# A change to a kernel

A Trainium2 kernel in Tile for eight cores. Each change is traced through the code before it is run; then its result is given, and at the end why.

## The inputs

From the reference program:

~~~python
D_MODEL = 2048
BATCH = 1
SEQ = 512
DEPTH = 1
CHUNK = 64
PLE_DIM = 256
D_MIX = D_MODEL
RET_WIDTH = D_MIX // 2
DIFF_WIDTH = D_MIX - RET_WIDTH
RET_HEADS = 8
RET_DV = RET_WIDTH // RET_HEADS
RET_DK = RET_DV // 2
DIFF_HEADS = 8
DIFF_DV = DIFF_WIDTH // DIFF_HEADS
DIFF_DH = DIFF_DV // 2
Q_BLOCK = 128
ROPE_BASE = 10000.0
EPS = 1e-6
RET_Q_COLS = RET_HEADS * RET_DK
RET_K_COLS = RET_HEADS * RET_DK
RET_V_COLS = RET_WIDTH
RET_G_COLS = RET_WIDTH
DIFF_Q_COLS = DIFF_HEADS * 2 * DIFF_DH
DIFF_K_COLS = DIFF_HEADS * 2 * DIFF_DH
DIFF_V_COLS = DIFF_WIDTH
DIFF_G_COLS = DIFF_WIDTH
D_IN = RET_Q_COLS + RET_K_COLS + RET_V_COLS + RET_G_COLS + DIFF_Q_COLS + DIFF_K_COLS + DIFF_V_COLS + DIFF_G_COLS
kernel_name = 'hybrid_retention_diffattn_layer'
F32 = jnp.float32
_first_inputs = setup_float32
_narrow_inputs = setup_float32
~~~

The reference program's inputs, by name, type and shape, before any split over the cores:

~~~text
x: bfloat16 [1, 512, 2048]
p: bfloat16 [1, 1, 512, 256]
attn_norm: bfloat16 [1, 2048]
w_in: bfloat16 [1, 2048, 7168]
ret_gn: bfloat16 [1, 1024]
diff_qn: bfloat16 [1, 64]
diff_kn: bfloat16 [1, 64]
diff_lq1: bfloat16 [1, 64]
diff_lk1: bfloat16 [1, 64]
diff_lq2: bfloat16 [1, 64]
diff_lk2: bfloat16 [1, 64]
diff_subln: bfloat16 [1, 128]
w_out: bfloat16 [1, 2048, 2048]
ple_norm: bfloat16 [1, 2048]
w_ple_gate: bfloat16 [1, 2048, 2048]
w_ple_proj: bfloat16 [1, 256, 2048]
~~~

## The kernel

This version passes the check below. Lines that stand in the diff are not repeated here, as marked.

~~~python
import math
import numpy as np
import ml_dtypes
import concourse.bass as bass
from concourse import mybir
F32 = mybir.dt.float32
BF = mybir.dt.bfloat16
AF = mybir.ActivationFunctionType
OP = mybir.AluOpType
AX = mybir.AxisListType
P = 128
S = 512
D = 2048
NT = S // P
NK = D // P
EPS = 1e-6
LAM_INIT = 0.8 - 0.6 * math.exp(-0.3 * 0)
NEG = -1.0e30
# ... lines 19 to 27 stand in the diff
    rotk = np.zeros((128, 128), np.float32)
    for a in range(64):
        selq[a, a] = 1.0
        selk[64 + a, a] = 1.0
    for a in range(32):
        rotq[a + 32, a] = -1.0
# ... lines 34 to 48 stand in the diff
    j = np.arange(128)[:, None]
    i = np.arange(512)[None, :]
    dist = np.abs(i - j)
    keep = (j // 64) <= (i // 64)
    for h in range(8):
        lg = np.log1p(-np.exp2(-5.0 - h))
        out[h] = np.where(keep, np.exp(dist * lg), 0.0) * (64.0 ** -0.5)
    return out.astype(np.float32).astype(ml_dtypes.bfloat16)
I32 = mybir.dt.int32
KAPPA = 2.0 ** -40
SS_MAX = 2.0 ** 48
LAM_MAX = 2.0 ** 52
EXP_MAX = 88.0
def _rsqrt(nc, pool, x, n, tag):
    sh = pool.tile([P, n], I32, name=tag + "s")
    nc.vector.tensor_scalar(sh[:], x.bitcast(I32), 1, None, OP.logical_shift_right)
# ... lines 65 to 75 stand in the diff
    x = ins["x"][0]
    w_in = ins["w_in"][0]
    w_out = ins["w_out"][0]
# ... lines 79 to 94 stand in the diff
        nc.scalar.dma_start(out=vecs[0:16, :], in_=ins["attn_norm"][0].rearrange("(k p) -> k p", p=P))
        groups = [(0, 2), (2, 2), (4, 4), (8, 4), (12, 4)]
        xs_t, w1_t = [], []
        for gi, (k0, nk) in enumerate(groups):
            xs_t.append(cp.tile([P, NT, nk * P], BF, name=f"xin{gi}"))
            w1_t.append(cp.tile([P, nk, 3, P], BF, name=f"w1_{gi}"))
        def load_x(gi):
            k0, nk = groups[gi]
            nc.sync.dma_start(
                out=xs_t[gi][:], in_=x[:, k0 * P:(k0 + nk) * P].rearrange("(t p) c -> p t c", p=P))
        load_x(0)
        pid = nc.sync.partition_id()
        gpid = nc.gpsimd.partition_id()
        w_seg = w_in.rearrange("(k p) (s c) -> p k s c", p=P, s=7)
        def load_w1(gi):
            k0, nk = groups[gi]
            for j in range(3):
                nc.sync.dma_start(out=w1_t[gi][:, :, j, :], in_=w_seg[:, k0:k0 + nk, 3 + j, bass.ds(pid * P, P)])
        load_w1(0)
# ... lines 114 to 130 stand in the diff
            in_=w_out.rearrange("(q p) c -> p q c", p=P)[:, :, bass.ds(pid * 256, 256)])
# ... lines 132 to 145 stand in the diff
            out=vecs[18:20, :], in_=ins["ple_norm"][0, bass.ds(gpid * 256, 256)].rearrange("(k p) -> k p", p=P))
        for c in range(2):
            nc.gpsimd.dma_start(out=vecs[20:21, c * 64:(c + 1) * 64], in_=ins["diff_qn"][:, :])
            nc.gpsimd.dma_start(out=vecs[21:22, c * 64:(c + 1) * 64], in_=ins["diff_kn"][:, :])
# ... lines 150 to 199 stand in the diff
        nc.vector.tensor_copy(gcol[:, 21:22], gps2[:, 21:22])
        vtok = cp.tile([P, NT], F32, name="vtok")
        nc.vector.reduce_sum(vtok[:], ssp[:], AX.X)
        nc.vector.tensor_scalar(vtok[:], vtok[:], 1.0 / D, EPS, OP.mult, OP.add)
        rs = cp.tile([P, NT], F32, name="rs")
        nc.scalar.activation(rs[:], vtok[:], AF.Sqrt)
        nc.vector.reciprocal(rs[:], rs[:])
        rs2 = cp.tile([P, NT], F32, name="rs2")
        nc.vector.tensor_tensor(rs2[:], rs[:], rs[:], OP.mult)
        rsh = cp.tile([P, NT], F32, name="rsh")
        nc.vector.tensor_scalar(rsh[:], rs[:], 0.5, None, OP.mult)
        epsv = cp.tile([P, NT], F32, name="epsv")
        nc.vector.tensor_scalar(epsv[:], vtok[:], EPS, None, OP.mult)
# ... lines 213 to 218 stand in the diff
        kss = cp.tile([P, NT, 2], F32, name="kss")
        kr = cp.tile([P, NT, 2], F32, name="kr")
        kt = cp.tile([P, NT, 2, 64], BF, name="kt")
        for hf in range(2):
            nc.scalar.activation(ksq[:, 2 * hf:2 * hf + 2, :, :].rearrange("p t a c -> p t (a c)"),
                                 a_kv[hf][:, :, 0, :], AF.Square)
        nc.vector.reduce_sum(kss[:], ksq[:], AX.X)
        nc.vector.tensor_tensor(kss[:], kss[:], epsv64[:], OP.add)
        nc.scalar.activation(kr[:], kss[:], AF.Sqrt, scale=1.0 / 64)
# ... lines 228 to 294 stand in the diff
                                     scale=qr[:, t, c:c + 1], accum_out=l2[:, c:c + 1])
                e2.append(e)
# ... lines 297 to 455 stand in the diff
~~~

## The check

Each version is built for the chip and then run in the instruction-level simulator with its race detector on. The run must end, and the outputs must be finite and agree with the reference within bounds. A version can fail by a data race, a semaphore race, a deadlock, NaN or inf, wrong values, a read of memory that it has not written, or a refusal by the build. The simulator fills memory that was never written with NaN and refuses most reads of bytes that still belong to an earlier tile. Tile gives a tile its slot at its first write; tiles of one tag take their slots in the order in which the code first writes them, while other ready work may be reordered; a deadlock over slots is found when the kernel is built.

## Change 1, to the kernel above

~~~diff
--- before.py
+++ after.py
@@ -19,9 +19,7 @@
 GROUPS = [list(range(8))]
 def input_shard_spec():
     return {}
-def _const_pack():
-    i = np.arange(128)
-    blockones = (i[:, None] // 64 == i[None, :] // 64).astype(np.float32)
+def _rope_pack():
     selq = np.zeros((128, 128), np.float32)
     rotq = np.zeros((128, 128), np.float32)
     selk = np.zeros((128, 128), np.float32)
@@ -34,15 +32,11 @@
         rotq[a, a + 32] = 1.0
         rotk[64 + a + 32, a] = -1.0
         rotk[64 + a, a + 32] = 1.0
-    mlhs = np.zeros((128, 128), np.float32)
-    mlhs[0, 0:64] = 1.0
-    mrhs = np.zeros((128, 64), np.float32)
-    mrhs[0, :] = NEG
     inv_freq = 10000.0 ** (-np.arange(32, dtype=np.float64) / 32)
     ang = np.arange(S, dtype=np.float64)[None, :] * inv_freq[:, None]
     cos = np.tile(np.cos(ang), (4, 1)).astype(np.float32)
     sin = np.tile(np.sin(ang), (4, 1)).astype(np.float32)
-    pack = np.concatenate([blockones, selq, rotq, selk, rotk, mlhs, mrhs, cos, sin], axis=1)
+    pack = np.concatenate([selq, rotq, selk, rotk, cos, sin], axis=1)
     return pack.astype(ml_dtypes.bfloat16)
 def _decay_pack():
     out = np.zeros((8, 128, 512), np.float64)
@@ -65,11 +59,23 @@
     y = pool.tile([P, n], F32, name=tag + "y")
     nc.vector.tensor_scalar(y[:].bitcast(I32), sh[:], -1.0, 1597463007.0, OP.mult, OP.add)
     t = pool.tile([P, n], F32, name=tag + "t")
-    for _ in range(3):
+    for _ in range(2):
         nc.vector.tensor_tensor(t[:], x, y[:], OP.mult)
         nc.vector.scalar_tensor_tensor(t[:], t[:], -0.5, y[:], OP.mult, OP.mult)
         nc.vector.scalar_tensor_tensor(y[:], t[:], 1.5, y[:], OP.add, OP.mult)
     return y
+class _Fill:
+    def __init__(self):
+        self.queue = []
+        self.done = 0
+    def add(self, gen):
+        self.queue.append(gen)
+    def to(self, cycles):
+        while self.done < cycles and self.queue:
+            try:
+                self.done += next(self.queue[0])
+            except StopIteration:
+                self.queue.pop(0)
 def kernel(tc, ins, outs):
     nc = tc.nc
     out = outs[0][0]
@@ -79,16 +85,26 @@
     w_g = ins["w_ple_gate"][0]
     w_p = ins["w_ple_proj"][0]
     p_in = ins["p"][0, 0]
-    consts_d = nc.inline_tensor(_const_pack(), name="kpack")
+    rope_d = nc.inline_tensor(_rope_pack(), name="krope")
     ident_d = nc.inline_tensor(np.eye(128, dtype=np.float32).astype(ml_dtypes.bfloat16), name="kident")
     decay_d = nc.inline_tensor(_decay_pack(), name="kdecay")
+    def after(inst, earlier):
+        tc.add_manual_dep(inst.ins, earlier.ins.name,
+                          mybir.DependencyInfo(mybir.DependencyClass.NoSync, mybir.DependencyReason.DATA),
+                          reason="issue order")
+        return inst
     from contextlib import ExitStack
     with ExitStack() as es:
         cp = es.enter_context(tc.sbuf_pool(name="const", bufs=1))
         wk = es.enter_context(tc.sbuf_pool(name="work", bufs=2))
         acc = es.enter_context(tc.psum_pool(name="acc", bufs=4))
-        xtp = es.enter_context(tc.psum_pool(name="xtp", bufs=2))
-        scp = es.enter_context(tc.psum_pool(name="scp", bufs=2))
+        scp = es.enter_context(tc.psum_pool(name="scp", bufs=4))
+        mall = [cp.tile([P, 8, 2, P], BF, name=f"mall{t}") for t in range(NT)]
+        hall = [cp.tile([P, 8, 258], BF, name=f"hall{t}") for t in range(NT)]
+        oall = [cp.tile([P, 8, 256], BF, name=f"oall{t}") for t in range(NT)]
+        cc = es.enter_context(tc.collective(
+            replica_groups=GROUPS, shared_outs=[t_[:] for t_ in (*mall, *hall, *oall)], sems=12))
+        es.enter_context(tc.manual_schedule(engines={mybir.EngineType.PE}))
         ident = cp.tile([P, P], BF, name="ident")
         nc.scalar.dma_start(out=ident[:], in_=ident_d[:, :])
         vecs = cp.tile([22, P], BF, name="vecs")
@@ -114,17 +130,20 @@
         for gi in range(1, len(groups)):
             load_x(gi)
             load_w1(gi)
-        pack = cp.tile([P, 6 * 128 + 64 + 1024], BF, name="pack")
-        nc.sync.dma_start(out=pack[:], in_=consts_d[:, :])
-        wqk = cp.tile([P, NK, 2, 64], BF, name="wqk")
+        wv = [cp.tile([P, 8, P], BF, name=f"wv{i}") for i in range(2)]
+        for i in range(2):
+            nc.sync.dma_start(out=wv[i][:], in_=w_seg[:, 8 * i:8 * i + 8, 1, bass.ds(pid * P, P)])
+        rope = cp.tile([P, 512 + 1024], BF, name="rope")
+        wqk = [cp.tile([P, 8, 2, 64], BF, name=f"wqk{i}") for i in range(2)]
         w_qk = w_in[:, 0:1024].rearrange("(k p) (s c) -> p k s c", p=P, s=2)
-        for j in range(2):
-            nc.sync.dma_start(out=wqk[:, :, j, :], in_=w_qk[:, :, j, bass.ds(pid * 64, 64)])
-        wv = cp.tile([P, NK, P], BF, name="wv")
-        nc.sync.dma_start(out=wv[:], in_=w_seg[:, :, 1, bass.ds(pid * P, P)])
-        wgt = cp.tile([P, NK, 2, P], BF, name="wgt")
-        nc.sync.dma_start(out=wgt[:, :, 0, :], in_=w_seg[:, :, 2, bass.ds(pid * P, P)])
-        nc.sync.dma_start(out=wgt[:, :, 1, :], in_=w_seg[:, :, 6, bass.ds(pid * P, P)])
+        for i in range(2):
+            for j in range(2):
+                nc.sync.dma_start(out=wqk[i][:, :, j, :], in_=w_qk[:, 8 * i:8 * i + 8, j, bass.ds(pid * 64, 64)])
+        nc.sync.dma_start(out=rope[:], in_=rope_d[:, :])
+        wgt = [cp.tile([P, 8, 2, P], BF, name=f"wgt{i}") for i in range(2)]
+        for i in range(2):
+            for j, seg in enumerate((2, 6)):
+                nc.sync.dma_start(out=wgt[i][:, :, j, :], in_=w_seg[:, 8 * i:8 * i + 8, seg, bass.ds(pid * P, P)])
         wo = cp.tile([P, 2, 8, 256], BF, name="wo")
         nc.sync.dma_start(
             out=wo[:].rearrange("p a r c -> p (a r) c"),
@@ -132,14 +151,29 @@
         xcol = cp.tile([P, NT, 256], BF, name="xcol")
         nc.sync.dma_start(
             out=xcol[:], in_=x.rearrange("(t p) c -> p t c", p=P)[:, :, bass.ds(pid * 256, 256)])
-        wg = cp.tile([P, NK, 256], BF, name="wg")
-        nc.sync.dma_start(
-            out=wg[:], in_=w_g.rearrange("(q p) c -> p q c", p=P)[:, :, bass.ds(pid * 256, 256)])
         wpj = cp.tile([P, 2, 256], BF, name="wpj")
         nc.sync.dma_start(
             out=wpj[:], in_=w_p.rearrange("(q p) c -> p q c", p=P)[:, :, bass.ds(pid * 256, 256)])
         pin = cp.tile([P, NT, 256], BF, name="pin")
         nc.sync.dma_start(out=pin[:], in_=p_in.rearrange("(t p) c -> p t c", p=P))
+        wg = cp.tile([P, NK, 256], BF, name="wg")
+        nc.sync.dma_start(
+            out=wg[:], in_=w_g.rearrange("(q p) c -> p q c", p=P)[:, :, bass.ds(pid * 256, 256)])
+        junkw = cp.tile([P, S], BF, name="junkw")
+        nc.vector.memset(junkw[:], 0.0)
+        ones2 = cp.tile([P, 2], BF, name="ones2")
+        nc.gpsimd.memset(ones2[:], 0.0)
+        nc.gpsimd.memset(ones2[0:64, 0:1], 1.0)
+        nc.gpsimd.memset(ones2[64:128, 1:2], 1.0)
+        mlhs = cp.tile([P, P], BF, name="mlhs")
+        nc.gpsimd.memset(mlhs[:], 0.0)
+        nc.gpsimd.memset(mlhs[0:1, 0:64], 1.0)
+        mrhs = cp.tile([P, 64], BF, name="mrhs")
+        nc.gpsimd.memset(mrhs[:], 0.0)
+        nc.gpsimd.memset(mrhs[0:1, :], NEG)
+        qz = [cp.tile([P, S], BF, name=f"qz{c}") for c in range(2)]
+        nc.gpsimd.memset(qz[0][64:128, :], 0.0)
+        nc.gpsimd.memset(qz[1][0:64, :], 0.0)
         nc.gpsimd.dma_start(out=vecs[16:17, :], in_=ins["ret_gn"][:, bass.ds(gpid * P, P)])
         nc.gpsimd.dma_start(out=vecs[17:18, :], in_=ins["diff_subln"][:, :])
         nc.gpsimd.dma_start(
@@ -150,50 +184,56 @@
         lq = cp.tile([P, 4, 64], BF, name="lq")
         for n, key in enumerate(["diff_lq1", "diff_lq2", "diff_lk1", "diff_lk2"]):
             nc.gpsimd.dma_start(out=lq[:, n, :], in_=ins[key][0:1, :].broadcast_to([P, 64]))
-        blockones = pack[:, 0:128]
-        selq = pack[:, 128:256]
-        rotq = pack[:, 256:384]
-        selk = pack[:, 384:512]
-        rotk = pack[:, 512:640]
-        mlhs = pack[:, 640:768]
-        mrhs = pack[:, 768:832]
-        cosT = pack[:, 832:1344]
-        sinT = pack[:, 1344:1856]
+        selq = rope[:, 0:128]
+        rotq = rope[:, 128:256]
+        selk = rope[:, 256:384]
+        rotk = rope[:, 384:512]
+        cosT = rope[:, 512:1024]
+        sinT = rope[:, 1024:1536]
         decay = cp.tile([P, 512], BF, name="decay")
         nc.gpsimd.dma_start(out=decay[:], in_=decay_d[bass.ds(gpid, 1), :, :].rearrange("a p c -> p (a c)"))
-        onesbf = cp.tile([P, P], BF, name="onesbf")
-        nc.gpsimd.memset(onesbf[:], 1.0)
-        qz = [cp.tile([P, S], BF, name=f"qz{c}") for c in range(2)]
-        nc.gpsimd.memset(qz[0][:], 0.0)
-        nc.gpsimd.memset(qz[1][:], 0.0)
+        warm = acc.tile([P, S], F32, name="acc")
+        for _ in range(6):
+            nc.tensor.matmul(warm[:], junkw[:, 0:P], junkw[:], start=True, stop=True)
         gcol = cp.tile([P, 22], F32, name="gcol")
-        gps = xtp.tile([P, 16], BF, name="xt")
+        gps = scp.tile([P, 16], BF, name="sc")
         nc.tensor.transpose(gps[:], vecs[0:16, :], ident[0:16, 0:16])
         nc.vector.tensor_copy(gcol[:, 0:16], gps[:])
         ssp = cp.tile([P, NT, len(groups)], F32, name="ssp")
         xT = [cp.tile([P, S], BF, name=f"xT{k}") for k in range(NK)]
         a_q = acc.tile([P, S], F32, name="acc")
         a_kv = [acc.tile([P, 2, 2, P], F32, name="acc") for _ in range(2)]
-        for gi, (k0, nk) in enumerate(groups):
-            xg = xs_t[gi]
-            for kk in range(nk):
-                k = k0 + kk
-                ps = xtp.tile([P, S], BF, name="xt")
+        where = {k0 + kk: (gi, kk) for gi, (k0, nk) in enumerate(groups) for kk in range(nk)}
+        def transpose_x(k):
+            gi, kk = where[k]
+            ps = scp.tile([P, S], BF, name="sc")
+            for t in range(NT):
+                nc.tensor.transpose(ps[:, t * P:(t + 1) * P], xs_t[gi][:, t, kk * P:(kk + 1) * P], ident[:])
+            if k % 4 == 3:
+                nc.scalar.activation(xT[k][:], ps[:], AF.Copy, scale=gcol[:, k:k + 1])
+            else:
+                nc.vector.tensor_scalar(xT[k][:], ps[:], gcol[:, k:k + 1], None, OP.mult)
+            if kk == groups[gi][1] - 1:
                 for t in range(NT):
-                    nc.tensor.transpose(ps[:, t * P:(t + 1) * P], xg[:, t, kk * P:(kk + 1) * P], ident[:])
-                nc.vector.tensor_scalar(xT[k][:], ps[:], gcol[:, k:k + 1], None, OP.mult)
-                w = w1_t[gi]
-                nc.tensor.matmul(a_q[:], w[:, kk, 0, :], xT[k][:], start=(k == 0), stop=(k == NK - 1))
-                for t in range(NT):
-                    nc.tensor.matmul(a_kv[t // 2][:, t % 2, :, :].rearrange("p a c -> p (a c)"),
-                                     xT[k][:, t * P:(t + 1) * P],
-                                     w[:, kk, 1:3, :].rearrange("p a c -> p (a c)"),
-                                     start=(k == 0 and t % 2 == 0), stop=(k == NK - 1 and t % 2 == 1))
+                    junk = wk.tile([P, 512], BF, name="junk")
+                    nc.scalar.activation(junk[:, 0:groups[gi][1] * P], xs_t[gi][:, t, :], AF.Square,
+                                         accum_out=ssp[:, t, gi:gi + 1])
+        def project1(k):
+            gi, kk = where[k]
+            w = w1_t[gi]
+            nc.tensor.matmul(a_q[:], w[:, kk, 0, :], xT[k][:], start=(k == 0), stop=(k == NK - 1))
             for t in range(NT):
-                junk = wk.tile([P, 512], BF, name="junk")
-                nc.scalar.activation(junk[:, 0:nk * P], xg[:, t, :], AF.Square,
-                                     accum_out=ssp[:, t, gi:gi + 1])
-        gps2 = xtp.tile([P, 22], BF, name="xt")
+                nc.tensor.matmul(a_kv[t // 2][:, t % 2, :, :].rearrange("p a c -> p (a c)"),
+                                 xT[k][:, t * P:(t + 1) * P],
+                                 w[:, kk, 1:3, :].rearrange("p a c -> p (a c)"),
+                                 start=(k == 0 and t % 2 == 0), stop=(k == NK - 1 and t % 2 == 1))
+        transpose_x(0)
+        transpose_x(1)
+        for k in range(NK):
+            if k + 2 < NK:
+                transpose_x(k + 2)
+            project1(k)
+        gps2 = scp.tile([P, 22], BF, name="sc")
         nc.tensor.transpose(gps2[:], vecs[0:22, :], ident[0:22, 0:22])
         nc.vector.tensor_copy(gcol[:, 16:20], gps2[:, 16:20])
         nc.vector.tensor_scalar(gcol[:, 20:21], gps2[:, 20:21], 64.0 ** -0.5, None, OP.mult)
@@ -213,6 +253,45 @@
         epsv64 = cp.tile([P, NT, 2], F32, name="epsv64")
         for c in range(2):
             nc.vector.tensor_scalar(epsv64[:, :, c], vtok[:], 64 * EPS, None, OP.mult)
+        fill = _Fill()
+        a_rv = acc.tile([P, NT, P], F32, name="acc")
+        rv = cp.tile([P, NT, P], BF, name="rv")
+        def proj_rv():
+            for k in range(NK):
+                for t in range(NT):
+                    nc.tensor.matmul(a_rv[:, t, :], xT[k][:, t * P:(t + 1) * P], wv[k // 8][:, k % 8, :],
+                                     start=(k == 0 and t == 0), stop=(k == NK - 1 and t == NT - 1))
+                yield 512
+            for t in range(NT):
+                nc.scalar.activation(rv[:, t, :], a_rv[:, t, :], AF.Copy, scale=rs2[:, t:t + 1])
+            yield 0
+        rA = cp.tile([P, S], BF, name="rA")
+        rB = cp.tile([P, S], BF, name="rB")
+        def proj_rqk():
+            a_r = acc.tile([P, S], F32, name="acc")
+            for k in range(NK):
+                nc.tensor.matmul(a_r[:], wqk[k // 8][:, k % 8, :, :].rearrange("p a c -> p (a c)"), xT[k][:],
+                                 start=(k == 0), stop=(k == NK - 1))
+                yield 512
+            nc.vector.tensor_tensor(rA[:], a_r[:], cosT, OP.mult)
+            nc.vector.tensor_tensor(rB[:], a_r[:], sinT, OP.mult)
+            yield 0
+        u = [cp.tile([P, 2, P], BF, name=f"u{t}") for t in range(NT)]
+        def proj_g(t):
+            ag = acc.tile([P, 2, P], F32, name="acc")
+            for k in range(NK):
+                nc.tensor.matmul(ag[:].rearrange("p a c -> p (a c)"), xT[k][:, t * P:(t + 1) * P],
+                                 wgt[k // 8][:, k % 8, :, :].rearrange("p a c -> p (a c)"),
+                                 start=(k == 0), stop=(k == NK - 1))
+                yield 256
+            th = wk.tile([P, 2, P], BF, name="th")
+            nc.scalar.activation(th[:], ag[:], AF.Tanh, scale=rsh[:, t:t + 1])
+            nc.vector.scalar_tensor_tensor(u[t][:], th[:], 1.0, ag[:], OP.add, OP.mult)
+            yield 0
+        fill.add(proj_rv())
+        fill.add(proj_rqk())
+        for t in range(NT):
+            fill.add(proj_g(t))
         dv = cp.tile([P, NT, P], BF, name="dv")
         kn = cp.tile([P, S], BF, name="kn")
         ksq = cp.tile([P, NT, 2, 64], F32, name="ksq")
@@ -228,67 +307,62 @@
         nc.vector.reciprocal(kr[:], kr[:])
         for hf in range(2):
             sl = slice(2 * hf, 2 * hf + 2)
-            nc.vector.tensor_tensor(
+            last_kt = nc.vector.tensor_tensor(
                 kt[:, sl, :, :], a_kv[hf][:, :, 0, :].rearrange("p t (a c) -> p t a c", a=2),
                 kr[:, sl, :].unsqueeze(3).broadcast_to([P, 2, 2, 64]), OP.mult)
+        qsq = cp.tile([P, S], BF, name="qsq")
+        nc.scalar.activation(qsq[:], a_q[:], AF.Square)
+        for c in range(2):
+            r = slice(64 * c, 64 * c + 64)
+            if c == 0:
+                nc.vector.tensor_scalar(qz[c][r, :], a_q[r, :], gcol[r, 20:21], None, OP.mult)
+            else:
+                nc.scalar.activation(qz[c][r, :], a_q[r, :], AF.Copy, scale=gcol[r, 20:21])
         for t in range(NT):
             nc.scalar.activation(dv[:, t, :], a_kv[t // 2][:, t % 2, 1, :], AF.Copy, scale=rs[:, t:t + 1])
-        kps = xtp.tile([P, S], BF, name="xt")
-        for t in range(NT):
-            nc.tensor.transpose(kps[:, t * P:(t + 1) * P], kt[:, t, :, :].rearrange("p a c -> p (a c)"), ident[:])
-        nc.scalar.activation(kn[:], kps[:], AF.Copy, scale=gcol[:, 21:22])
-        for c in range(2):
-            r = slice(64 * c, 64 * c + 64)
-            nc.vector.tensor_scalar(qz[c][r, :], a_q[r, :], gcol[r, 20:21], None, OP.mult)
-        qsq = cp.tile([P, S], BF, name="qsq")
-        nc.scalar.activation(qsq[:], a_q[:], AF.Square)
+        fill.to(4000)
         qps = scp.tile([P, NT, 2], F32, name="sc")
         for t in range(NT):
-            nc.tensor.matmul(qps[:, t, :], qsq[:, t * P:(t + 1) * P], pack[:, 0:128:64], start=True, stop=True)
+            nc.tensor.matmul(qps[:, t, :], qsq[:, t * P:(t + 1) * P], ones2[:], start=True, stop=True)
         qss = cp.tile([P, NT, 2], F32, name="qss")
         nc.vector.tensor_tensor(qss[:], qps[:], epsv64[:], OP.add)
         qr = cp.tile([P, NT, 2], F32, name="qr")
         last_sqrt = nc.scalar.activation(qr[:], qss[:], AF.Sqrt, scale=1.0 / 64)
         nc.vector.reciprocal(qr[:], qr[:])
         lm = cp.tile([P, 2, 64], F32, name="lm")
-        nc.vector.tensor_tensor(lm[:], lq[:, 0:2, :], lq[:, 2:4, :], OP.mult)
+        after(nc.vector.tensor_tensor(lm[:], lq[:, 0:2, :], lq[:, 2:4, :], OP.mult), last_kt)
         ls = cp.tile([P, 2], F32, name="ls")
         nc.vector.reduce_sum(ls[:], lm[:], AX.X)
         nc.vector.tensor_scalar(ls[:], ls[:], EXP_MAX, None, OP.min)
         le = cp.tile([P, 2], F32, name="le")
-        lam_exp = nc.scalar.activation(le[:], ls[:], AF.Exp)
-        tc.add_manual_dep(lam_exp.ins, last_sqrt.ins.name,
-                          mybir.DependencyInfo(mybir.DependencyClass.NoSync, mybir.DependencyReason.DATA),
-                          reason="keep the sqrt table until the norms are done")
+        after(nc.scalar.activation(le[:], ls[:], AF.Exp), last_sqrt)
         lamc = cp.tile([P, 2], F32, name="lamc")
-        nc.vector.memset(lamc[:, 0:1], KAPPA)
+        nc.gpsimd.memset(lamc[:, 0:1], KAPPA)
         nc.vector.scalar_tensor_tensor(lamc[:, 1:2], le[:, 1:2], -LAM_INIT, le[:, 0:1], OP.add, OP.subtract)
         nc.vector.tensor_scalar(lamc[:, 1:2], lamc[:, 1:2], KAPPA, LAM_MAX, OP.mult, OP.min)
         nc.vector.tensor_scalar(lamc[:, 1:2], lamc[:, 1:2], -LAM_MAX, None, OP.max)
-        a_r = acc.tile([P, S], F32, name="acc")
-        for k in range(NK):
-            nc.tensor.matmul(a_r[:], wqk[:, k, :, :].rearrange("p a c -> p (a c)"), xT[k][:],
-                             start=(k == 0), stop=(k == NK - 1))
-        rA = cp.tile([P, S], BF, name="rA")
-        rB = cp.tile([P, S], BF, name="rB")
-        nc.vector.tensor_tensor(rA[:], a_r[:], cosT, OP.mult)
-        nc.vector.tensor_tensor(rB[:], a_r[:], sinT, OP.mult)
-        raw = cp.tile([P, NT, 2, P], BF, name="raw")
-        ssm = cp.tile([P, 2, NT], F32, name="ssm")
-        vs = cp.tile([P, 2, NT], F32, name="vs")
+        fill.to(5000)
+        kps = scp.tile([P, S], BF, name="sc")
         for t in range(NT):
+            nc.tensor.transpose(kps[:, t * P:(t + 1) * P], kt[:, t, :, :].rearrange("p a c -> p (a c)"), ident[:])
+        nc.scalar.activation(kn[:], kps[:], AF.Copy, scale=gcol[:, 21:22])
+        raw = [cp.tile([P, 2, P], BF, name=f"raw{t}") for t in range(NT)]
+        ssm = [cp.tile([P, 2], F32, name=f"ssm{t}") for t in range(NT)]
+        state = {}
+        def scores(t):
             nk = (t + 1) * P
-            scs, e2 = [], []
+            scs = []
             mx = wk.tile([P, 2], F32, name="mx")
             l2 = wk.tile([P, 2], F32, name="l2")
             for c in range(2):
                 sc = scp.tile([P, S], F32, name="sc")
                 nc.tensor.matmul(sc[:, 0:nk], qz[c][:, t * P:(t + 1) * P], kn[:, 0:nk], start=True, stop=False)
-                nc.tensor.matmul(sc[:, nk - 64:nk], mlhs, mrhs, start=False, stop=True)
+                nc.tensor.matmul(sc[:, nk - 64:nk], mlhs[:], mrhs[:], start=False, stop=True)
                 nc.vector.reduce_max(mx[:, c:c + 1], sc[:, 0:nk], AX.X)
                 scs.append(sc)
             ngm = wk.tile([P, 2], F32, name="ngm")
             nc.vector.scalar_tensor_tensor(ngm[:], mx[:], -1.0, qr[:, t, :], OP.mult, OP.mult)
+            e2 = []
             for c in range(2):
                 e = wk.tile([P, S], BF, name=f"e{c}")
                 nc.scalar.activation(e[:, 0:nk], scs[c][:, 0:nk], AF.Exp, bias=ngm[:, c:c + 1],
@@ -297,159 +371,149 @@
             r2 = wk.tile([P, 2], F32, name="r2")
             nc.vector.reciprocal(r2[:], l2[:])
             nc.vector.tensor_tensor(r2[:], r2[:], lamc[:], OP.mult)
-            dg = []
-            for c in range(2):
-                d_ = wk.tile([P, P], BF, name=f"dg{c}")
-                nc.vector.tensor_scalar(d_[:], ident[:], r2[:, c:c + 1], None, OP.mult)
-                dg.append(d_)
-            at = scp.tile([P, S], F32, name="sc")
+            a1 = wk.tile([P, S], BF, name="a1")
+            nc.vector.tensor_scalar(a1[:, 0:nk], e2[1][:, 0:nk], r2[:, 1:2], None, OP.mult)
+            a0 = wk.tile([P, S], BF, name="a0")
+            nc.vector.scalar_tensor_tensor(a0[:, 0:nk], e2[0][:, 0:nk], r2[:, 0:1], a1[:, 0:nk], OP.mult, OP.add)
+            state[t] = a0
+        def attn_T(t):
+            nk = (t + 1) * P
+            at = scp.tile([P, S], BF, name="sc")
             for kb in range(t + 1):
-                for c in range(2):
-                    nc.tensor.matmul(at[:, kb * P:(kb + 1) * P], e2[c][:, kb * P:(kb + 1) * P], dg[c][:],
-                                     start=(c == 0), stop=(c == 1))
+                nc.tensor.transpose(at[:, kb * P:(kb + 1) * P], state[t][:, kb * P:(kb + 1) * P], ident[:])
             ats = wk.tile([P, S], BF, name="ats")
-            nc.vector.tensor_copy(ats[:, 0:nk], at[:, 0:nk])
+            if t % 2:
+                nc.scalar.copy(ats[:, 0:nk], at[:, 0:nk])
+            else:
+                nc.vector.tensor_copy(ats[:, 0:nk], at[:, 0:nk])
+            state[t] = ats
+        def attn_pv(t):
             do = scp.tile([P, P], F32, name="sc")
             for kb in range(t + 1):
-                nc.tensor.matmul(do[:], ats[:, kb * P:(kb + 1) * P], dv[:, kb, :], start=(kb == 0), stop=(kb == t))
+                nc.tensor.matmul(do[:], state[t][:, kb * P:(kb + 1) * P], dv[:, kb, :], start=(kb == 0), stop=(kb == t))
             j2 = wk.tile([P, P], F32, name="j2")
-            nc.scalar.activation(j2[:], do[:], AF.Square, accum_out=ssm[:, 1, t:t + 1])
-            nc.vector.tensor_copy(raw[:, t, 1, :], do[:])
-        a_rv = acc.tile([P, NT, P], F32, name="acc")
-        for t in range(NT):
-            for k in range(NK):
-                nc.tensor.matmul(a_rv[:, t, :], xT[k][:, t * P:(t + 1) * P], wv[:, k, :],
-                                 start=(k == 0), stop=(k == NK - 1))
-        rv = cp.tile([P, NT, P], BF, name="rv")
-        for t in range(NT):
-            nc.scalar.activation(rv[:, t, :], a_rv[:, t, :], AF.Copy, scale=rs2[:, t:t + 1])
-        qk_r = []
-        for sel, rot, nm in ((selq, rotq, "rq"), (selk, rotk, "rk")):
+            nc.scalar.activation(j2[:], do[:], AF.Square, accum_out=ssm[t][:, 1:2])
+            nc.vector.tensor_copy(raw[t][:, 1, :], do[:])
+        qk_r = [cp.tile([P, S], BF, name=nm) for nm in ("rq", "rk")]
+        def rotate(i):
+            sel, rot = ((selq, rotq), (selk, rotk))[i]
             ps = scp.tile([P, S], F32, name="sc")
             nc.tensor.matmul(ps[:], sel, rA[:], start=True, stop=False)
             nc.tensor.matmul(ps[:], rot, rB[:], start=False, stop=True)
-            sb = cp.tile([P, S], BF, name=nm)
-            nc.scalar.copy(sb[:], ps[:])
-            qk_r.append(sb)
-        rq, rk = qk_r
-        pts = []
-        for b in range(NT):
+            nc.scalar.copy(qk_r[i][:], ps[:])
+        pts = [cp.tile([P, S - b * P], BF, name=f"pt{b}") for b in range(NT)]
+        def ret_scores(b):
             n = S - b * P
             ps = scp.tile([P, S], F32, name="sc")
-            nc.tensor.matmul(ps[:, 0:n], rk[:, b * P:(b + 1) * P], rq[:, b * P:S], start=True, stop=True)
-            pt = cp.tile([P, n], BF, name=f"pt{b}")
-            nc.vector.tensor_tensor(pt[:], ps[:, 0:n], decay[:, 0:n], OP.mult)
-            pts.append(pt)
-        for t in range(NT):
+            nc.tensor.matmul(ps[:, 0:n], qk_r[1][:, b * P:(b + 1) * P], qk_r[0][:, b * P:S], start=True, stop=True)
+            nc.vector.tensor_tensor(pts[b][:], ps[:, 0:n], decay[:, 0:n], OP.mult)
+        def ret_pv(t):
             ro = scp.tile([P, P], F32, name="sc")
             for b in range(t + 1):
                 nc.tensor.matmul(ro[:], pts[b][:, (t - b) * P:(t - b + 1) * P], rv[:, b, :],
                                  start=(b == 0), stop=(b == t))
             j2 = wk.tile([P, P], F32, name="j2")
-            nc.scalar.activation(j2[:], ro[:], AF.Square, accum_out=ssm[:, 0, t:t + 1])
-            nc.vector.tensor_copy(raw[:, t, 0, :], ro[:])
-        nc.vector.scalar_tensor_tensor(vs[:, 0, :], ssm[:, 0, :], 1.0 / P, epsv[:], OP.mult, OP.add)
-        nc.vector.tensor_scalar(vs[:, 1, :], ssm[:, 1, :], 1.0 / P, EPS * KAPPA * KAPPA, OP.mult, OP.add)
-        fin = cp.tile([P, NT], F32, name="fin")
-        nc.vector.tensor_scalar(fin[:], ssm[:, 1, :], SS_MAX, 1.0 - LAM_INIT, OP.is_lt, OP.mult)
-        nc.vector.tensor_tensor(fin[:], fin[:], rsh[:], OP.mult)
-        fn = _rsqrt(nc, cp, vs[:].rearrange("p a t -> p (a t)"), 2 * NT, "fn")
-        nc.vector.tensor_tensor(fn[:, 0:NT], fn[:, 0:NT], rsh[:], OP.mult)
-        nc.vector.tensor_tensor(fn[:, NT:2 * NT], fn[:, NT:2 * NT], fin[:], OP.mult)
-        mall = [cp.tile([P, 8, 2, P], BF, name=f"mall{t}") for t in range(NT)]
-        hall = [cp.tile([P, 8, 2, P], BF, name=f"hall{t}") for t in range(NT)]
-        sall = cp.tile([P, 8, NT], F32, name="sall")
-        oall = [cp.tile([P, 8, 256], BF, name=f"oall{t}") for t in range(NT)]
-        shared = [t_[:] for t_ in (*mall, *hall, sall, *oall)]
-        with tc.collective(replica_groups=GROUPS, shared_outs=shared, sems=13) as cc:
-            for t in range(NT):
-                ag = acc.tile([P, 2, P], F32, name="acc")
-                for k in range(NK):
-                    nc.tensor.matmul(ag[:].rearrange("p a c -> p (a c)"), xT[k][:, t * P:(t + 1) * P],
-                                     wgt[:, k, :, :].rearrange("p a c -> p (a c)"),
-                                     start=(k == 0), stop=(k == NK - 1))
-                th = wk.tile([P, 2, P], BF, name="th")
-                nc.scalar.activation(th[:], ag[:], AF.Tanh, scale=rsh[:, t:t + 1])
-                u = wk.tile([P, 2, P], BF, name="u")
-                nc.vector.scalar_tensor_tensor(u[:], th[:], 1.0, ag[:], OP.add, OP.mult)
-                m = wk.tile([P, 2, P], BF, name="m")
-                for a in range(2):
-                    nc.vector.scalar_tensor_tensor(m[:, a, :], raw[:, t, a, :], fn[:, a * NT + t:a * NT + t + 1],
-                                                   u[:, a, :], OP.mult, OP.mult)
-                mp = xtp.tile([P, 2, P], BF, name="xt")
-                for a in range(2):
-                    nc.tensor.transpose(mp[:, a, :], m[:, a, :], ident[:])
-                ms = wk.tile([P, 2, P], BF, name="ms")
-                nc.vector.tensor_scalar(ms[:, 0, :], mp[:, 0, :], gcol[:, 16:17], None, OP.mult)
-                nc.scalar.activation(ms[:, 1, :], mp[:, 1, :], AF.Copy, scale=gcol[:, 17:18])
-                cc.remote_dma_broadcast_einops(
-                    mall[t][:].rearrange("p r a c -> p r (a c)"), ms[:].rearrange("p a c -> p (a c)"),
-                    remote_sem=cc.sems[t], repeat="R p f -> S p R f")
-            for t in range(NT):
-                cc.wait_inc(cc.sems[t], 16, acquire=[mall[t][:]])
-            pT = cp.tile([P, 2, S], BF, name="pT")
+            nc.scalar.activation(j2[:], ro[:], AF.Square, accum_out=ssm[t][:, 0:1])
+            nc.vector.tensor_copy(raw[t][:, 0, :], ro[:])
+        mm = [cp.tile([P, 2, P], BF, name=f"mm{t}") for t in range(NT)]
+        def norms(t):
+            vs = wk.tile([P, 2], F32, name="vs")
+            nc.vector.scalar_tensor_tensor(vs[:, 0:1], ssm[t][:, 0:1], 1.0 / P, epsv[:, t:t + 1], OP.mult, OP.add)
+            nc.vector.tensor_scalar(vs[:, 1:2], ssm[t][:, 1:2], 1.0 / P, EPS * KAPPA * KAPPA, OP.mult, OP.add)
+            fin = wk.tile([P, 2], F32, name="fin")
+            nc.vector.memset(fin[:, 0:1], 1.0)
+            nc.vector.tensor_scalar(fin[:, 1:2], ssm[t][:, 1:2], SS_MAX, 1.0 - LAM_INIT, OP.is_lt, OP.mult)
+            nc.vector.tensor_scalar(fin[:], fin[:], rsh[:, t:t + 1], None, OP.mult)
+            fn = _rsqrt(nc, wk, vs[:], 2, "fn")
+            nc.vector.tensor_tensor(fn[:], fn[:], fin[:], OP.mult)
             for a in range(2):
-                ps = xtp.tile([P, S], BF, name="xt")
+                nc.vector.scalar_tensor_tensor(mm[t][:, a, :], raw[t][:, a, :], fn[:, a:a + 1],
+                                               u[t][:, a, :], OP.mult, OP.mult)
+        def send_m(t):
+            mp = scp.tile([P, 2, P], BF, name="sc")
+            for a in range(2):
+                nc.tensor.transpose(mp[:, a, :], mm[t][:, a, :], ident[:])
+            ms = cp.tile([P, 2, P], BF, name=f"ms{t}")
+            nc.vector.tensor_scalar(ms[:, 0, :], mp[:, 0, :], gcol[:, 16:17], None, OP.mult)
+            nc.scalar.activation(ms[:, 1, :], mp[:, 1, :], AF.Copy, scale=gcol[:, 17:18])
+            cc.remote_dma_broadcast_einops(
+                mall[t][:].rearrange("p r a c -> p r (a c)"), ms[:].rearrange("p a c -> p (a c)"),
+                remote_sem=cc.sems[t], repeat="R p f -> S p R f")
+            cc.wait_inc(cc.sems[t], 16, acquire=[mall[t][:]])
+        pT = cp.tile([P, 2, S], BF, name="pT")
+        pp = cp.tile([P, NT, 256], F32, name="pp")
+        def p_T():
+            for a in range(2):
+                ps = scp.tile([P, S], BF, name="sc")
                 for t in range(NT):
                     nc.tensor.transpose(ps[:, t * P:(t + 1) * P], pin[:, t, a * P:(a + 1) * P], ident[:])
                 nc.scalar.copy(pT[:, a, :], ps[:])
-            pp = cp.tile([P, NT, 256], F32, name="pp")
-            for t in range(NT):
-                ps = scp.tile([P, 256], F32, name="sc")
-                for a in range(2):
-                    nc.tensor.matmul(ps[:], pT[:, a, t * P:(t + 1) * P], wpj[:, a, :], start=(a == 0), stop=(a == 1))
-                nc.scalar.activation(pp[:, t, :], ps[:], AF.Copy, scale=0.5)
-            hb = cp.tile([P, NT, 2, P], BF, name="hb")
-            part = cp.tile([P, NT], F32, name="part")
-            for t in range(NT):
-                hp = acc.tile([P, 2, P], F32, name="acc")
+        def p_proj(t):
+            ps = scp.tile([P, 256], F32, name="sc")
+            for a in range(2):
+                nc.tensor.matmul(ps[:], pT[:, a, t * P:(t + 1) * P], wpj[:, a, :], start=(a == 0), stop=(a == 1))
+            nc.scalar.activation(pp[:, t, :], ps[:], AF.Copy, scale=0.5)
+        hb = cp.tile([P, NT, 256], BF, name="hb")
+        hs = [cp.tile([P, 258], BF, name=f"hs{t}") for t in range(NT)]
+        def proj_out(t):
+            hp = acc.tile([P, 256], F32, name="acc")
+            for a in range(2):
+                for r in range(8):
+                    nc.tensor.matmul(hp[:], mall[t][:, r, a, :], wo[:, a, r, :],
+                                     start=(a == 0 and r == 0), stop=(a == 1 and r == 7))
+            nc.vector.tensor_tensor(hb[:, t, :], hp[:], xcol[:, t, :], OP.add)
+            j3 = wk.tile([P, 256], F32, name="j3")
+            nc.scalar.activation(j3[:], hb[:, t, :], AF.Square, accum_out=hs[t][:, 256:258].bitcast(F32))
+        def send_h(t):
+            hx = scp.tile([P, 2, P], BF, name="sc")
+            for ct in range(2):
+                nc.tensor.transpose(hx[:, ct, :], hb[:, t, ct * P:(ct + 1) * P], ident[:])
+            nc.vector.tensor_scalar(hs[t][:, 0:P], hx[:, 0, :], gcol[:, 18:19], None, OP.mult)
+            nc.scalar.activation(hs[t][:, P:2 * P], hx[:, 1, :], AF.Copy, scale=gcol[:, 19:20])
+            cc.remote_dma_broadcast_einops(hall[t][:], hs[t][:], remote_sem=cc.sems[4 + t], repeat="R p f -> S p R f")
+            cc.wait_inc(cc.sems[4 + t], 16, acquire=[hall[t][:]])
+        def gate(t):
+            gp = acc.tile([P, 256], F32, name="acc")
+            for r in range(8):
                 for ct in range(2):
-                    nc.tensor.matmul(hp[:, ct, :], xcol[:, t, ct * P:(ct + 1) * P], ident[:], start=True, stop=False)
-                    for a in range(2):
-                        for r in range(8):
-                            nc.tensor.matmul(hp[:, ct, :], wo[:, a, r, ct * P:(ct + 1) * P], mall[t][:, r, a, :],
-                                             start=False, stop=(a == 1 and r == 7))
-                hs = wk.tile([P, 2, P], BF, name="hs")
-                nc.vector.tensor_scalar(hs[:, 0, :], hp[:, 0, :], gcol[:, 18:19], None, OP.mult)
-                nc.vector.tensor_scalar(hs[:, 1, :], hp[:, 1, :], gcol[:, 19:20], None, OP.mult)
-                cc.remote_dma_broadcast_einops(
-                    hall[t][:].rearrange("p r a c -> p r (a c)"), hs[:].rearrange("p a c -> p (a c)"),
-                    remote_sem=cc.sems[4 + t], repeat="R p f -> S p R f")
-                h2 = wk.tile([P, 2, P], BF, name="h2")
-                nc.scalar.activation(h2[:], hp[:], AF.Square)
-                hc = wk.tile([P, 2, P], BF, name="hc")
-                nc.scalar.copy(hc[:], hp[:])
-                sp = scp.tile([P, 1], F32, name="sc")
-                for ct in range(2):
-                    nc.tensor.matmul(sp[:], h2[:, ct, :], onesbf[:, 0:1], start=(ct == 0), stop=(ct == 1))
-                nc.vector.tensor_copy(part[:, t:t + 1], sp[:])
-                hx = xtp.tile([P, 2, P], BF, name="xt")
-                for ct in range(2):
-                    nc.tensor.transpose(hx[:, ct, :], hc[:, ct, :], ident[:])
-                nc.scalar.copy(hb[:, t, :, :], hx[:])
-            for t in range(NT):
-                cc.wait_inc(cc.sems[4 + t], 16, acquire=[hall[t][:]])
-            cc.remote_dma_broadcast_einops(sall[:], part[:], remote_sem=cc.sems[8], repeat="R p f -> S p R f")
-            cc.wait_inc(cc.sems[8], 16, acquire=[sall[:]])
-            hss = cp.tile([P, NT], F32, name="hss")
-            nc.vector.reduce_sum(hss[:], sall[:].rearrange("p r t -> p t r"), AX.X)
+                    nc.tensor.matmul(gp[:], hall[t][:, r, ct * P:(ct + 1) * P], wg[:, r * 2 + ct, :],
+                                     start=(r == 0 and ct == 0), stop=(r == 7 and ct == 1))
+            hss = wk.tile([P, 1], F32, name="hss")
+            nc.vector.reduce_sum(hss[:], hall[t][:, :, 256:258].bitcast(F32).rearrange("p r a -> p (r a)"), AX.X)
             nc.vector.tensor_scalar(hss[:], hss[:], 1.0 / D, EPS, OP.mult, OP.add)
-            rh = _rsqrt(nc, cp, hss[:], NT, "rh")
+            rh = _rsqrt(nc, wk, hss[:], 1, "rh")
             nc.vector.tensor_scalar(rh[:], rh[:], 0.5, None, OP.mult)
-            for t in range(NT):
-                gp = acc.tile([P, 256], F32, name="acc")
-                for r in range(8):
-                    for ct in range(2):
-                        nc.tensor.matmul(gp[:], hall[t][:, r, ct, :], wg[:, r * 2 + ct, :],
-                                         start=(r == 0 and ct == 0), stop=(r == 7 and ct == 1))
-                th = wk.tile([P, 256], BF, name="tg")
-                nc.scalar.activation(th[:], gp[:], AF.Tanh, scale=rh[:, t:t + 1])
-                o1 = wk.tile([P, 256], F32, name="o1")
-                nc.vector.scalar_tensor_tensor(o1[:], th[:], 1.0, pp[:, t, :], OP.add, OP.mult)
-                ob = wk.tile([P, 256], BF, name="ob")
-                nc.vector.tensor_tensor(ob[:], o1[:], hb[:, t, :, :].rearrange("p a c -> p (a c)"), OP.add)
-                cc.remote_dma_broadcast_einops(oall[t][:], ob[:], remote_sem=cc.sems[9 + t], repeat="R p f -> S p R f")
-            for t in range(NT):
-                cc.wait_inc(cc.sems[9 + t], 16, acquire=[oall[t][:]])
-            for t in range(NT):
-                nc.sync.dma_start(out=out[t * P:(t + 1) * P, :], in_=oall[t][:].rearrange("p r c -> p (r c)"))
+            th = wk.tile([P, 256], BF, name="tg")
+            nc.scalar.activation(th[:], gp[:], AF.Tanh, scale=rh[:])
+            o1 = wk.tile([P, 256], F32, name="o1")
+            nc.vector.scalar_tensor_tensor(o1[:], th[:], 1.0, pp[:, t, :], OP.add, OP.mult)
+            ob = cp.tile([P, 256], BF, name=f"ob{t}")
+            nc.vector.tensor_tensor(ob[:], o1[:], hb[:, t, :], OP.add)
+            cc.remote_dma_broadcast_einops(oall[t][:], ob[:], remote_sem=cc.sems[8 + t], repeat="R p f -> S p R f")
+            cc.wait_inc(cc.sems[8 + t], 16, acquire=[oall[t][:]])
+            nc.sync.dma_start(out=out[t * P:(t + 1) * P, :], in_=oall[t][:].rearrange("p r c -> p (r c)"))
+        steps = [
+            (6500, scores, 0), (7500, scores, 1), (10000, attn_T, 0), (11000, attn_pv, 0), (11000, scores, 2),
+            (13000, attn_T, 1), (14000, attn_pv, 1), (14500, scores, 3), (16000, attn_T, 2), (17200, rotate, 0),
+            (17200, attn_pv, 2), (17700, rotate, 1), (19000, attn_T, 3), (19500, ret_scores, 0), (19800, ret_scores, 1),
+            (20500, attn_pv, 3), (20500, ret_scores, 2), (20800, ret_scores, 3), (21500, ret_pv, 0), (21800, ret_pv, 1),
+            (22300, ret_pv, 2), (22600, ret_pv, 3), (22600, norms, 0), (22900, norms, 1), (24400, send_m, 0), (25000, send_m, 1), (25000, norms, 2),
+            (25500, norms, 3), (28400, send_m, 2), (30000, proj_out, 0), (32000, send_h, 0),
+        ]
+        for at, fn_, t in steps:
+            fill.to(at)
+            fn_(t)
+        fill.to(1 << 30)
+        p_T()
+        send_m(3)
+        for t in range(NT):
+            p_proj(t)
+        proj_out(1)
+        proj_out(2)
+        send_h(1)
+        proj_out(3)
+        send_h(2)
+        gate(0)
+        send_h(3)
+        for t in range(1, NT):
+            gate(t)
~~~

### Trace

1. The diff, in order.
   - Constants: `_const_pack` becomes `_rope_pack` (512 + 1024 columns). `blockones`, `mlhs` and `mrhs` leave it.
   - `_rsqrt`: 2 rounds instead of 3. New class `_Fill`, a queue of generators counted in cycles.
   - Pools: `xtp` goes and `scp` has 4 slots. `mall`, `hall` (258 wide) and `oall` move to the top, with 12 semaphores. PE gets `manual_schedule`.
   - Loads: `wv`, `wqk` and `wgt` are split in two. `junkw`, `ones2`, `mlhs`, `mrhs` and `qz` are memset.
   - First projection: `warm` matmuls, and transposes two k ahead of `project1`.
   - Generators `proj_rv`, `proj_rqk` and `proj_g(t)` are queued; `u[t]` is now a list of const tiles.
   - Attention, retention, norms, sends, output and gate become functions run from `steps`, with `fill.to(at)` before each.

2. Constant slices. `rope[:, 0:512]` holds the four 128-column matrices, `512:1024` cos and `1024:1536` sin, in the order of the concatenate. `ones2` columns 0 and 1 mark partition halves 0:64 and 64:128, as `pack[:, 0:128:64]` did. `mlhs` is zeroed, then row 0 columns 0:64 set to 1; `mrhs` row 0 gets NEG. Each byte is memset before its reader. The two `qz` memsets cover the halves that the loop over `c` does not write.

3. PSUM slots. `acc` 4 and `scp` 4 fill the 8 banks, one tile of at most 2 KiB each. First writes of `acc`: warm 0, a_q 1, a_kv 2 and 3, a_rv 0, a_r 1, ag0 2, ag1 3, ag2 0, ag3 1, hp0 2. Does a_rv need a reader of warm first? `warm` has no reader, so it is free after its six matmuls. a_r needs `qsq` and both `qz` writes, which stand before `fill.to(4000)`. ag0 and ag1 need `kt`, `dv` and `ksq` done, also earlier in the code. No cycle shows here.

4. Shared bank of a_rv. `start=(k == 0 and t == 0)` clears the bank's bits once. By the Trainium skill's PSUM page a matmul without first_mm overwrites where the bit is clear and adds where it is set, so t = 1, 2, 3 at k = 0 overwrite their own columns. The four column ranges are disjoint, so the sums are right.

5. First projection. `transpose_x(0)` and `transpose_x(1)` precede `project1(0)`; at k = 7, `transpose_x(9)` precedes `project1(7)`; at k = 14 and 15 none remains. Every `xT[k]` is written before its read. The `scp` slots rotate with evacuation by VectorE or ScalarE.

6. The fill count, since readers are now placed by cycle numbers.
   - `proj_rv`: 16 yields of 512, ending at 8192.
   - `proj_rqk`: 16 of 512, ending at 16384.
   - `proj_g(t)`: 16 of 256 each, so the matmuls end at 20480, 24576, 28672 and 32768.
   - The code after a generator's last counted yield runs only at a further `next`. `while self.done < cycles` allows that only if the target exceeds those totals.

7. Are `rA`, `rB` and `rv` written in time? `(17200, rotate, 0)` has target 17200 > 16384, so `rA` and `rB` are emitted. `(21500, ret_pv, 0)` has 21500 > 8192, so `rv` is emitted. Both hold.

8. Attention order. `scores(0)` at 6500 and `scores(1)` at 7500 leave `state[0]` and `state[1]` in the two `a0` slots. `attn_T(0)` at 10000 reads the first before `scores(2)` at 11000 reuses it. `attn_T(1)` at 13000 precedes `scores(3)` at 14500, and `attn_T(3)` at 19000 follows it. `ats` at t = 2 follows `attn_pv(0)`. `scores(t)` uses two `sc` slots, whose readers come at once. This order closes.

9. Is `u[t]` written before `norms(t)` reads it? The only writer is `nc.vector.scalar_tensor_tensor(u[t][:], th[:], 1.0, ag[:], OP.add, OP.mult)`, at the end of `proj_g(t)`. The reader is `nc.vector.scalar_tensor_tensor(mm[t][:, a, :], raw[t][:, a, :], fn[:, a:a + 1], u[t][:, a, :], ...)`.
   - t = 0: target 22600 > 20480. Fill passes g0's tail and stops at 16384 + 25·256 = 22784. `u[0]` is written.
   - t = 1: `fill.to(22900)` makes one more trip, to 23040. That is 10 of g1's 16 yields; its `th` and `u[1]` lines have not been emitted. `norms(1)` then reads `u[1]`, which no instruction has written.
   - Next, `fill.to(24400)` stops at exactly 24576, before the tail of g1. Only `fill.to(25000)` emits the write to `u[1]`.

10. Could another line give `u[1]` its bytes earlier? `u = [cp.tile(...) ...]` only names the tiles; a slot comes with the first write, and no memset or DMA touches them. Could the tracked order put the later write first? A read that stands first in the code makes the later write wait for the read, not the reverse. VectorE is not in the manual schedule, which names PE only, but reordering would have to respect that dependency. The read therefore finds nothing written on any schedule.

11. The other trips. `norms(2)` at 25000: g2 ends at 28672, so `u[2]` is unwritten. `norms(3)` at 25500: g3 ends at 32768, so `u[3]` is unwritten. Three of four tiles are read too early. `send_m(1..3)` would then broadcast the result.

12. Remaining places, briefly. `hs[t][:, 256:258].bitcast(F32)` starts at byte 512, a multiple of 4, and `gate` reads the same two columns from `hall`. `ssm[t]` and `raw[t]` are written by `ret_pv(t)` and `attn_pv(t)` no later than 22600, ahead of the norms. Semaphores 0–3, 4–7 and 8–11 are used once each with a wait of 16, matching `sems=12`. `proj_out(0)` at 30000 follows `send_m(0)`'s `wait_inc`. `ms{t}`, `hs{t}` and `ob{t}` have their own tags, so no send's source is reused.

13. Two rounds in `_rsqrt` lose some accuracy. After a seed good to a few percent, two Newton rounds leave an error near 1e-5, below bf16 rounding. That closes.

14. Weighing. The premature read in `norms(1)` is fixed by arithmetic on `steps` and does not depend on timing. It would surface as a read of a tile without written bytes, refused when met, ahead of any NaN that would otherwise reach an output. A builder reporting it as a slot deadlock is a lesser possibility. The forecast is an unwritten read of `u[1]`.

Verdict before the run: it reads memory that it has not written, or goes out of bounds (chance of passing: 4 in 100).

### Result

The version read memory that it had not written, or went out of bounds.

~~~text
concourse.bass_interp.WorkerFailure: Worker process crashed during simulation: 1 (exit code 1), 2 (exit code 1), 3 (exit code 1), 4 (exit code 1), 5 (exit code 1), 6 (exit code 1), 7 (exit code 1), 8 (exit code 1)
Worker 1 raised RuntimeError: Attempt to read data for sbuf tensor u1_491 (id: 98) accessed memory that's uninitialized
(The other workers' errors are in this exception's `raised`, and on stderr.)
~~~

## Why change 1 failed

Another version passed the same check. Against the failing version (the hunks that bear on the fault; 3 others are left out):

~~~diff
--- before.py
+++ after.py
@@ -497,13 +497,14 @@
             (13000, attn_T, 1), (14000, attn_pv, 1), (14500, scores, 3), (16000, attn_T, 2), (17200, rotate, 0),
             (17200, attn_pv, 2), (17700, rotate, 1), (19000, attn_T, 3), (19500, ret_scores, 0), (19800, ret_scores, 1),
             (20500, attn_pv, 3), (20500, ret_scores, 2), (20800, ret_scores, 3), (21500, ret_pv, 0), (21800, ret_pv, 1),
-            (22300, ret_pv, 2), (22600, ret_pv, 3), (22600, norms, 0), (22900, norms, 1), (24400, send_m, 0), (25000, send_m, 1), (25000, norms, 2),
-            (25500, norms, 3), (28400, send_m, 2), (30000, proj_out, 0), (32000, send_h, 0),
+            (22300, ret_pv, 2), (22600, ret_pv, 3), (22600, norms, 0), (24400, send_m, 0), (24600, norms, 1), (26000, send_m, 1),
+            (28700, norms, 2), (29800, send_m, 2), (30000, proj_out, 0), (32000, send_h, 0),
         ]
         for at, fn_, t in steps:
             fill.to(at)
             fn_(t)
         fill.to(1 << 30)
+        norms(3)
         p_T()
         send_m(3)
         for t in range(NT):
~~~

The rule comes from the code and the check's statement: a tile's bytes must be written before they are read, and `norms(t)` reads `u[t]`, whose only writer is the tail of `proj_g(t)`.

`_Fill.to` loops `while self.done < cycles and self.queue`, so a tail after the last counted yield is emitted only for a target above the generator's running total. Those totals are 8192 for `proj_rv`, 16384 for `proj_rqk`, 20480 for `proj_g(0)`, 24576 for `proj_g(1)`, 28672 and 32768. At `(22900, norms, 1)` the count reaches 23040, 10 of the 16 yields of `proj_g(1)`. The write to `u[1]` is emitted only at `fill.to(25000)`, after the read. The message names exactly this tile: `u1_491 ... uninitialized`.

The repair places `(24600, norms, 1)` above 24576 and `(28700, norms, 2)` above 28672, and calls `norms(3)` after `fill.to(1 << 30)`. Each write now stands before its read, which cures the order rather than silencing the check. `norms(0)` was already safe, since 22600 exceeds 20480.

A chip would be harmed too (not run): by the code, `norms(1)` would multiply whatever bytes lie there into `mm[1]`, and `send_m(1)` would broadcast the product.

The trace in hindsight. The forecast was right. Step 9 decided it, on the totals of step 6: 23040 is 10 yields into `proj_g(1)`, and the message names `u1`. One sentence of step 1 is false in a detail: `gate`, `send_m(3)` and the later `proj_out` and `send_h` calls run after the loop over `steps`, not from it; the forecast does not rest on that. The result settles step 14's doubt about a slot deadlock: the build finished and the simulation met the read. Step 11's early reads of `u[2]` and `u[3]` follow from the same arithmetic; the run stopped at `u1`, and the passing version moves both. Step 13's seed accuracy of a few percent rested on a figure that is not printed; this failing run does not test it.

To carry over. Where generators are advanced by a cycle budget, compare each reader's target with the running total at which its writer's tail is emitted: with `done < cycles` the target must exceed that total, and stopping exactly on it leaves the tail unemitted.
